# A change to a kernel

A Trainium2 kernel in raw Bass. Each change is traced through the code before it is run; then its result is given, and at the end why.

## The inputs

From the reference program:

~~~python
D_MODEL = 1024
BATCH = 1
SEQ = 512
DEPTH = 2
CHUNK = 64
EPS = 1e-6
ROPE_THETA = 10000.0
A_WIDTH = 512
A_GROUPS = 4
A_GROUP_DIM = A_WIDTH // A_GROUPS
A_BLOCK = 128
B_HEADS = 4
B_HEAD_DIM = 128
B_WIDTH = B_HEADS * B_HEAD_DIM
IDX_HEADS = 8
IDX_DIM = 64
TOPK_MAX = 256
Q_BLOCK = 128
SPLIT_SIZES = (A_WIDTH, A_WIDTH, A_WIDTH,
               B_WIDTH, B_WIDTH, B_WIDTH, B_WIDTH,
               IDX_HEADS * IDX_DIM, IDX_DIM, IDX_HEADS,
               D_MODEL, D_MODEL)
IN_WIDTH = sum(SPLIT_SIZES)
kernel_name = "hybrid_gmlp_dsa_gated_trunk"
_drawn_inputs = setup_inputs
def setup_inputs(seed: int = 0) -> dict:
    key = jax.random.key(seed)
    ks = jax.random.split(key, 16)
    f32 = jnp.float32
    nrm = lambda k, shape, scale: jax.random.normal(k, shape, f32) * scale
    return {
        "x": jax.random.normal(ks[0], (BATCH, SEQ, D_MODEL), f32),
        "norm_g": 1.0 + nrm(ks[1], (DEPTH, D_MODEL), 0.02),
        "w_in": nrm(ks[2], (DEPTH, D_MODEL, IN_WIDTH), D_MODEL ** -0.5),
        "gate_b": nrm(ks[3], (DEPTH, 2, D_MODEL), 0.02),
        "a_ln_g": 1.0 + nrm(ks[4], (DEPTH, A_WIDTH), 0.02),
        "a_ln_b": nrm(ks[5], (DEPTH, A_WIDTH), 0.02),
        "a_ws": nrm(ks[6], (DEPTH, A_GROUPS, A_BLOCK, A_BLOCK), A_BLOCK ** -0.5),
        "a_bs": 1.0 + nrm(ks[7], (DEPTH, A_GROUPS, A_BLOCK), 0.02),
        "q_norm_g": 1.0 + nrm(ks[8], (DEPTH, B_HEAD_DIM), 0.02),
        "k_norm_g": 1.0 + nrm(ks[9], (DEPTH, B_HEAD_DIM), 0.02),
        "w_oa": nrm(ks[10], (DEPTH, A_WIDTH, D_MODEL), A_WIDTH ** -0.5),
        "w_ob": nrm(ks[11], (DEPTH, B_WIDTH, D_MODEL), B_WIDTH ** -0.5),
        "w_out": nrm(ks[12], (DEPTH, D_MODEL, D_MODEL), D_MODEL ** -0.5),
    }
def setup_inputs(seed=0):
    import zlib
    import numpy as np
    out = dict(_drawn_inputs(seed))
    spreads = {}
    factors = {'norm_g': 3.473,
     'gate_b': 8.0,
     'a_ln_g': 8.0,
     'a_ln_b': 8.0,
     'a_bs': 8.0,
     'q_norm_g': 8.0,
     'k_norm_g': 8.0}
    for name, (base, spread) in spreads.items():
        noise = np.random.default_rng([zlib.crc32(name.encode()), seed]).standard_normal(out[name].shape)
        drawn = base * np.exp(spread * noise) if base else spread * noise
        out[name] = __import__('jax').numpy.asarray(drawn.astype(out[name].dtype))
    for name, factor in factors.items():
        out[name] = (out[name] * factor).astype(out[name].dtype)
    return out
~~~

## The kernel

This version passes the check below. Parts that the changes do not touch are left out, as marked.

~~~python
from contextlib import ExitStack
import concourse.bass as bass
import numpy as np
from concourse import mybir
from concourse.alu_op_type import AluOpType as ALU
F32 = mybir.dt.float32
F32R = mybir.dt.float32r
ACT = mybir.ActivationFunctionType
AX = mybir.AxisListType
P = 128
DEPTH, SEQ, D = 2, 512, 1024
CHUNK = 64
EPS = 1e-6
ROPE_THETA = 10000.0
A_WIDTH, A_GROUPS = 512, 4
HEADS, DH = 4, 128
IH, ID = 8, 64
TOPK = min(256, SEQ // 4)
SPLITS = dict(u=A_WIDTH, va=A_WIDTH, za=A_WIDTH, q=HEADS * DH, k=HEADS * DH, vb=HEADS * DH, zb=HEADS * DH,
              iq=IH * ID, ik=ID, iw=IH, ga=D, gb=D)
COL = dict(zip(SPLITS, np.cumsum([0] + list(SPLITS.values())[:-1]).tolist()))
IN_WIDTH = sum(SPLITS.values())
TILES = SEQ // P
ORDER = [1, 0, 3, 2]
assert TOPK >= P
KD = D // P
W512 = 512
SMALL = ID + IH
INDEX = IH * ID + SMALL
ROT_I = (IH + 1) * ID
ATT_SCALE = DH ** -0.5
IDX_SCALE = ID ** -0.5 * IH ** -0.5
FILL = -(2.0 ** 126)
TAKEN = -(2.0 ** 127)
SILU_HALF = 0.5
GROUPS = [
    ("iq", "w_in", COL["iq"], 4), ("k", "w_in", COL["k"], 4), ("q", "w_in", COL["q"], 4),
    ("vb", "w_in", COL["vb"], 4), ("va", "w_in", COL["va"], 4), ("u", "w_in", COL["u"], 4),
    ("zb", "w_in", COL["zb"], 4), ("za", "w_in", COL["za"], 4),
    ("ga", "w_in", COL["ga"], 4), ("ga", "w_in", COL["ga"] + W512, 4),
    ("oa", "w_oa", 0, 8),
    ("gb", "w_in", COL["gb"], 4), ("gb", "w_in", COL["gb"] + W512, 4),
    ("ob", "w_ob", 0, 8),
    ("out", "w_out", 0, 14),
]
N_PARAMS = 5
TOKEN_MAJOR = {"iq", "k", "q", "vb", "va", "out"}
FIRST_JOB = np.cumsum([0] + [g[3] for g in GROUPS]).tolist()
NJOBS = FIRST_JOB[-1]
NQ = 4
RAW = 4
WARM_UP = 20
GBANKS = 3
PRODUCTS = ["a11", "a12", "s5", "s6", "s3", "s4", "a22"]
W_BLOCK = {"a11": (0, 0), "a12": (1, 0), "s5": (0, 1), "s6": (1, 1), "s3": (1, 1), "s4": (0, 1), "a22": (1, 0)}
W_ADDS = {"s5", "s3", "s4", "a22"}
W_HOME = {"a11": (0, 0), "a12": (0, 1), "s5": (1, 0), "s6": (1, 1), "s3": (0, 0), "s4": (1, 0), "a22": (1, 1)}
SUM_BANK = {"a11": (2, 1), "a12": (7, 3), "s5": (5, 6), "s6": (5, 6), "s3": (2, 1), "s4": (2, 1), "a22": (2, 1)}
OPENS = {"a11", "a12", "s5"}
GOES_TO = {"a11": (0, 0, 1), "a12": (0, 0, 1), "s5": (1, 1, -1), "s6": (0, 1, -1), "s3": (0, 1, -1), "s4": (1, 1, -1),
           "a22": (1, 0, 1)}
HALF_K = KD // 2
OUT_G = len(GROUPS) - 1
OUT_U = OUT_G * NQ
UNITS = OUT_U + 2 * len(PRODUCTS)
LATE_UNITS = [0, 1, 3, 4, 5, 6, 7, 8, 9, 10]
S6_JOB, S3_JOB, S4_JOB, BOTTOM_JOB = 3, 5, 7, 8
def jobs_of(name):
    return [FIRST_JOB[g] + j for g in range(len(GROUPS)) if GROUPS[g][0] == name for j in range(GROUPS[g][3])]
JOB_IQ, JOB_K, JOB_Q, JOB_VB, JOB_VA, JOB_U, JOB_ZB, JOB_ZA, JOB_GA, JOB_OA, JOB_GB, JOB_OB, JOB_OUT = (
    jobs_of(n) for n in ("iq", "k", "q", "vb", "va", "u", "zb", "za", "ga", "oa", "gb", "ob", "out"))
PLAIN = JOB_OUT[0]
BANK_USES = [sum(n % GBANKS == b for n in range(PLAIN)) + (b > 0) for b in range(GBANKS)]
def job_of(name, pos):
    return PLAIN + 2 * PRODUCTS.index(name) + pos
def tiles_of_job(n):
    i, pos = divmod(n - PLAIN, 2)
    name = PRODUCTS[i]
    low, half, sign = GOES_TO[name]
    return name, pos, 2 * low + 1 - pos, half, sign
TILE_DONE = {t: max(n - PLAIN + 1 for n in JOB_OUT if tiles_of_job(n)[2] == t) for t in range(TILES)}
assert [TILE_DONE[t] for t in ORDER] == [9, 10, 13, 14]
AFTER_QI = {JOB_IQ[t] + 2: t for t in range(TILES)}
AFTER_K = {JOB_K[t] + 2: t for t in range(TILES)}
AFTER_Q = {JOB_Q[t] + 2: t for t in range(TILES)}
IDX_STEPS = [(b, h) for b in range(1, TILES) for h in range(IH)]
AFTER_IDX = {6 + n // 2: [n - n % 2, n - n % 2 + 1] for n in range(len(IDX_STEPS))}
AFTER_WS = JOB_VA[2]
LN_TILES = {JOB_ZB[0]: [0, 1], JOB_ZB[1]: [2, 3]}
AFTER_MIX = {JOB_ZB[3]: [0, 1], JOB_ZA[0]: [2, 3]}
ATT_STEPS = [(h, b) for b in range(TILES) for h in range(HEADS)]
_slots = list(range(JOB_ZA[2], JOB_GA[-1] + 1)) + JOB_OA[1::2] + JOB_GB
AFTER_ATT = {_slots[i]: i for i in range(len(ATT_STEPS) + 2)}
SPLIT_YB = {JOB_GB[4]: [0, 1], JOB_GB[5]: [2], JOB_GB[6]: [3]}
assert min(SPLIT_YB) > max(AFTER_ATT)
X_AFTER = {2: [1], 3: [2], 4: [3]}
ROUNDS = TOPK // 8
TOPK_SLOTS = {10: [(1, 1)], 11: [(1, 1)], 12: [(1, 2)], 13: [(1, 2)], 14: [(1, 2)], 15: [(1, 3)], 16: [(1, 3)],
              17: [(1, 2)], 18: [(2, 3)], 19: [(2, 3)], 20: [(2, 3)], 21: [(2, 3)], 22: [(2, 3)],
              23: [(2, 1), (3, 2)], 28: [(3, 2)], 29: [(3, 1)], **{s: [(3, 1)] for s in range(32, 43)}}
class Signal:
    def __init__(self, ctx, nc, name, per_layer, seeded=True):
        self.sem, self.per = ctx.enter_context(nc.semaphore(name)), per_layer
        self.seeded = seeded
    def at(self, layer, n):
        return layer * self.per + (self.per if self.seeded else 0) + n
class Steps:
    def __init__(self, ctx, nc, name):
        self.sem, self.n, self.waited = ctx.enter_context(nc.semaphore(name)), 0, 0
    def link(self, engine, instruction):
        self.mark(instruction)
        self.join(engine)
    def mark(self, instruction):
        self.n += 1
        instruction.then_inc(self.sem, 1)
    def join(self, engine):
        if self.n > self.waited:
            engine.wait_ge(self.sem, self.n)
            self.waited = self.n
    def end_layer(self, engine):
        self.join(engine)
        engine.sem_clear(self.sem)
        self.n = self.waited = 0
def trunk(nc, x, norm_g, w_in, gate_b, a_ln_g, a_ln_b, a_ws, a_bs, q_norm_g, k_norm_g, w_oa, w_ob, w_out,
          ident, rope_cs, out):
    ctx = ExitStack()
    with ctx:
        def sb(name, shape, dt=F32, keep=ctx):
            return keep.enter_context(nc.sbuf_tensor(name, shape, dt))
        w_hi1 = sb("w_hi1", [P, KD, W512], F32R)
        with ExitStack() as early:
            index_hi = sb("index_hi", [P, KD, INDEX], F32R, keep=early)
            s_raw = sb("s_raw", [P, KD, SMALL], keep=early)
        w_hi0 = sb("w_hi0", [P, KD, W512], F32R)
        with ExitStack() as early:
# ... lines 136 to 138 left out
            with ExitStack() as inner:
                s4_hl = sb("s4_hl", [P, 2, HALF_K, SEQ // 2], F32R, keep=inner)
            with ExitStack() as inner:
                qi_t = sb("qi_t", [P, 2, IH // 2, SEQ - P], F32R, keep=inner)
                ki_hi = sb("ki_hi", [P, SEQ], F32R, keep=inner)
                ki_lo = sb("ki_lo", [P, SEQ], F32R, keep=inner)
        g_a = sb("g_a", [P, KD, SEQ])
# ... lines 146 to 164 left out
        with ExitStack() as early:
            norm_bc = sb("norm_bc", [P, D], keep=early)
            lng_bc = sb("lng_bc", [P, A_WIDTH], keep=early)
            lnb_bc = sb("lnb_bc", [P, A_WIDTH], keep=early)
# ... lines 169 to 209 left out
        bank = [ctx.enter_context(nc.psum_tensor(f"bank{i}", [P, W512], F32)) for i in range(8)]
        def sig(name, per, seeded=True):
            return Signal(ctx, nc, name, per, seeded)
        s_x0 = [ctx.enter_context(nc.semaphore(f"x_in{t}")) for t in range(TILES)]
        s_small_in = sig("small_weights_in", 16, False)
        s_norm0 = ctx.enter_context(nc.semaphore("first_norm_in"))
        s_norm = ctx.enter_context(nc.semaphore("second_norm_in"))
# ... lines 217 to 219 left out
        s_wraw = [ctx.enter_context(nc.semaphore(f"weights_raw{i}")) for i in range(RAW)]
        s_wadd = [ctx.enter_context(nc.semaphore(f"weights_added{i}")) for i in range(RAW)]
        s_whi = sig("weights_hi", UNITS)
        s_wlo = sig("weights_lo", UNITS)
        s_shi = sig("small_weights_hi", 1)
        s_slo = sig("small_weights_lo", 1)
        s_init = ctx.enter_context(nc.semaphore("tiles_initialised"))
# ... lines 227 to 263 left out
        s_ma = sig("branch_a_gated", KD)
        s_sum = sig("branches_added", KD)
        s_mhi = sig("merged_pair_hi", KD // 2)
        s_mlo = sig("merged_pair_lo", KD // 2)
        s_bhi = sig("merged_bottom_hi", 1)
        s_blo = sig("merged_bottom_lo", 1)
        s_qk = sig("scores", len(ATT_STEPS))
        s_max = sig("score_max", len(ATT_STEPS))
# ... lines 272 to 280 left out
        s_res = sig("residual_added", len(JOB_OUT))
        s_s5 = sig("s5_pair_made", HALF_K // 2)
        s_s5hi = sig("s5_pair_hi_written", HALF_K // 2)
        s_s5lo = sig("s5_pair_lo_written", HALF_K // 2)
        s_s6 = sig("s6_s3_made", 1)
        s_s4 = sig("s4_made", 1)
        s_shi3 = sig("s6_s3_s4_hi_written", 3)
        s_slo3 = sig("s6_s3_s4_lo_written", 3)
        s_out = ctx.enter_context(nc.semaphore("out_stored"))
        s_stash = sig("x_stashed_tiles_01", 16, False)
        s_stash2 = sig("x_stashed_tiles_23", 16, False)
        s_eye = ctx.enter_context(nc.semaphore("identity_in"))
        vec = Steps(ctx, nc, "vector_steps")
        act_ = Steps(ctx, nc, "scalar_steps")
        poo = Steps(ctx, nc, "gpsimd_steps")
        def seed(engine, *signals):
            for s in signals:
                engine.sem_inc(s.sem, s.per)
        block = ctx.enter_context(nc.Block())
        def block_cols(b):
            at = sum(P * (c + 1) for c in range(1, b))
            return slice(at, at + P * (b + 1))
        def weights(g):
            if g == 0:
                return index_hi[:, :, 0:W512], index_lo[:, :, 0:W512]
            return (w_hi1[:], w_lo1[:]) if g % 2 else (w_hi0[:], w_lo0[:])
        def slot_free(layer, g):
            if g >= 2:
                return s_job.at(layer, FIRST_JOB[g - 1])
            return s_job.at(layer, (job_of("s3", 1) + 1 if g == 0 else NJOBS) - NJOBS)
        def raw_slot(layer, u):
            return (layer * UNITS + u) % RAW
        def landed(layer, u):
            slot = raw_slot(layer, u)
            before = [(k, v) for k in range(layer + 1) for v in range(UNITS if k < layer else u + 1)
                      if raw_slot(k, v) == slot and unit_adds(v) == unit_adds(u)]
            return (s_wadd if unit_adds(u) else s_wraw)[slot], 16 * len(before)
        def unit_adds(u):
            return u >= OUT_U and PRODUCTS[(u - OUT_U) // 2] in W_ADDS
        def out_weights(layer, u):
            name, part = PRODUCTS[(u - OUT_U) // 2], (u - OUT_U) % 2
            low, half = W_BLOCK[name]
            row = low * HALF_K * P + 2 * part * P
            return w_out[layer:layer + 1, row:row + 2 * P, half * W512:(half + 1) * W512] \
                .rearrange("a (k p) n -> p (a k) n", p=P)
        def out_home(name):
            region, upper = W_HOME[name]
            k = slice(HALF_K * upper, HALF_K * upper + HALF_K)
            return ((w_hi1, w_lo1) if region else (w_hi0, w_lo0)), k
        def home(layer, u):
            if u < OUT_U:
                g, qt = divmod(u, NQ)
                return [w[:, 2 * qt:2 * qt + 2] for w in weights(g)], slot_free(layer, g)
            i, part = divmod(u - OUT_U, 2)
            name = PRODUCTS[i]
            pair, k = out_home(name)
            used = dict(a11=FIRST_JOB[OUT_G - 1], a12=FIRST_JOB[OUT_G - 1], s5=PLAIN, s6=PLAIN, s3=job_of("a11", 1) + 1,
                        s4=job_of("s5", 1) + 1, a22=job_of("s6", 1) + 1)[name]
            return [w[:, k.start + 2 * part:k.start + 2 * part + 2] for w in pair], s_job.at(layer, used)
        def small_view(tile, s):
            return tile[:, 2 * s:2 * s + 2].rearrange("p a (b q) -> p (a b) q", b=2)
        def top(tile, k=slice(0, HALF_K)):
            return tile[:, k, 0:SEQ // 2]
        def bottom(tile, k=slice(0, HALF_K)):
            return tile[:, k, SEQ // 2:SEQ]
        def left_operand(name):
            upper = slice(HALF_K, KD)
            return {"a11": (top(h_hi), top(h_lo)), "a12": (top(h_hi, upper), top(h_lo, upper)),
                    "a22": (bottom(h_hi, upper), bottom(h_lo, upper)), "s5": (bottom(h_hi), bottom(h_lo)),
                    "s6": (small_view(yb_hi, 0), small_view(yb_lo, 0)),
                    "s3": (small_view(yb_hi, 1), small_view(yb_lo, 1)),
                    "s4": (s4_hl[:, 0], s4_hl[:, 1])}[name]
        s4_raw = t_half[:].rearrange("p a (b q) -> p (a b) q", b=2)
        SUMS = ["s6", "s3", "s4"]
        def raw_sum(name):
            return {"s6": top(g_b, slice(HALF_K, KD)), "s3": top(g_b), "s4": s4_raw}[name]
        def quarters_in(j, engine):
            g = next(i for i in range(len(GROUPS)) if FIRST_JOB[i] <= j < FIRST_JOB[i + 1])
            if g == OUT_G:
                return [OUT_U + 4 + i for i, job in enumerate(LATE_UNITS) if job == j - PLAIN]
            slots = [0, 1, 2, 2] if GROUPS[g][3] == NQ else dict(scalar=[0, 1, 2, 3], vector=[1, 2, 4, 5])[engine]
            return [NQ * (g + 1) + qt for qt in range(NQ) if slots[qt] == j - FIRST_JOB[g]]
        @block.sync
        def _(sp):
            def x_in(i):
                t = ORDER[i]
                sp.dma_start(x_sb[:, t, :], x[t * P:(t + 1) * P, :]).then_inc(s_x0[i], 16)
            x_in(0)
            for layer in range(DEPTH):
                for u in range(UNITS):
                    g, qt = divmod(u, NQ)
                    if layer == 0:
                        for i in X_AFTER.get(u, []):
                            x_in(i)
                    if unit_adds(u):
                        continue
                    if layer > 0 or u >= RAW:
                        sp.wait_ge(s_wlo.sem, s_wlo.at(layer, u - RAW + 1))
                    slot = raw_slot(layer, u)
                    if u >= OUT_U:
                        part = out_weights(layer, u)
                    else:
                        name, matrix, col, _ = GROUPS[g]
                        src = dict(w_in=w_in, w_oa=w_oa, w_ob=w_ob)[matrix][layer:layer + 1]
                        if matrix in ("w_oa", "w_ob"):
                            part = src[:, qt * P:(qt + 1) * P, :].rearrange("a p (c n) -> (a p) c n", c=2)
                        else:
                            part = src[:, 2 * qt * P:(2 * qt + 2) * P, col:col + W512] \
                                .rearrange("a (k p) n -> p (a k) n", p=P)
                    sp.dma_start(w_raw[:, slot], part).then_inc(s_wraw[slot], 16)
            for name in ("a12", "s3", "s4", "a22"):
                for pos in range(2):
                    n = job_of(name, pos)
                    _, _, t, half, _ = tiles_of_job(n)
                    cols = slice(half * W512, (half + 1) * W512)
                    sp.wait_ge(s_res.sem, s_res.at(DEPTH - 1, n - PLAIN + 1))
                    sp.dma_start(out[t * P:(t + 1) * P, cols], x_sb[:, t, cols]).then_inc(s_out, 16)
            sp.wait_ge(s_out, 16 * 2 * TILES)
        @block.gpsimd
        def _(pool):
            seed(pool, s_xg, s_cos)
            for layer in range(DEPTH):
                l = slice(layer, layer + 1)
                pool.wait_ge(s_mlo.sem, s_mlo.at(layer, 0))
                pool.wait_ge(s_blo.sem, s_blo.at(layer, 0))
                pool.wait_ge(s_s5lo.sem, s_s5lo.at(layer, 0))
                pool.wait_ge(s_slo3.sem, s_slo3.at(layer, 0))
                if layer:
                    pool.dma_start(norm_bc[:], norm_g[layer]).then_inc(s_norm, 16)
                pool.dma_start(s_raw[:], w_in[l, :, COL["ik"]:COL["ik"] + SMALL]
                               .rearrange("a (k p) n -> p (a k) n", p=P)).then_inc(s_small_in.sem, 16)
                pool.wait_ge(s_xn.sem, s_xn.at(layer, 1))
                pool.dma_start(rope[:], rope_cs).then_inc(s_rope.sem, 16)
                for dst, src in ((kg_bc, k_norm_g), (qg_bc, q_norm_g)):
                    pool.dma_start(dst[:], src[l].to_broadcast([P, dst.shape[1]])).then_inc(s_kq.sem, 16)
                parameters = [
                    (lng_bc, a_ln_g[l].to_broadcast([P, A_WIDTH])),
                    (lnb_bc, a_ln_b[l].to_broadcast([P, A_WIDTH])),
                    (bs_bc, a_bs[l].rearrange("a (g i) -> a g i", g=A_GROUPS).to_broadcast([P, A_GROUPS, P])),
                    (ws_raw, a_ws[l].rearrange("a g i j -> i (a g) j")),
                    (gate_raw, gate_b[l].rearrange("a p c -> (a p) c"))]
                pool.wait_ge(s_xn.sem, s_xn.at(layer, 2))
                pool.wait_ge(s_res.sem, s_res.at(layer, 0))
                for t in range(TILES):
                    pool.wait_ge(s_x0[t], 16)
                stash = out.rearrange("(t p) d -> p t d", p=P)
                pool.dma_start(stash[:, 0:2], x_sb[:, 0:2]).then_inc(s_stash.sem, 16)
                pool.wait_ge(s_kq.sem, s_kq.at(layer, 32))
                pool.wait_ge(s_rope.sem, s_rope.at(layer, 16))
                def times_cos(n, tile, heads, dim, cos):
                    pool.wait_ge(s_rot.sem, s_rot.at(layer, n))
                    nc.gpsimd.tensor_tensor(
                        rope_a[:, 0:heads * dim].rearrange("p (h d) -> p h d", h=2 * heads),
                        tile.rearrange("p (h d) -> p h d", h=2 * heads),
                        cos.unsqueeze(1).to_broadcast([P, 2 * heads, dim // 2]), ALU.mult).then_inc(s_cos.sem, 1)
                for n in range(TILES):
                    pool.wait_ge(s_stage.sem, s_stage.at(layer, n + 1))
                    b = ORDER[n]
                    first = 0 if b else IH
                    times_cos(n, stage[:, n % 2, first * ID:ROT_I], IH + 1 - first, ID, ci[:, b])
                for n in range(2 * TILES):
                    g_bc = kg_bc if n < TILES else qg_bc
                    tile = stage[:, (TILES + n) % 2, 0:HEADS * DH].rearrange("p (h d) -> p h d", h=HEADS)
                    pool.wait_ge(s_rinv.sem, s_rinv.at(layer, n + 1))
                    poo.link(pool, nc.gpsimd.tensor_tensor(
                        tile, tile, rstd[:, HEADS * n:HEADS * n + HEADS].unsqueeze(2).to_broadcast([P, HEADS, DH]),
                        ALU.mult))
                    nc.gpsimd.tensor_tensor(tile, tile, g_bc[:].unsqueeze(1).to_broadcast([P, HEADS, DH]),
                                            ALU.mult).then_inc(s_xg.sem, 1)
                    pool.wait_ge(s_xg.sem, s_xg.at(layer, n + 1))
                    times_cos(TILES + n, stage[:, (TILES + n) % 2, 0:HEADS * DH], HEADS, DH, cq[:, n % TILES])
                    if n == 0:
                        pool.dma_start(stash[:, 2:4], x_sb[:, 2:4]).then_inc(s_stash2.sem, 16)
                    if n < N_PARAMS:
                        dst, src = parameters[n]
                        pool.dma_start(dst[:], src).then_inc(s_par.sem, 16)
                pool.wait_ge(s_yblo.sem, s_yblo.at(layer, HEADS))
                pool.wait_ge(s_stash.sem, s_stash.at(layer, 16))
                pool.wait_ge(s_stash2.sem, s_stash2.at(layer, 16))
                pool.dma_start(x_sb[:], out.rearrange("(t p) d -> p t d", p=P)).then_inc(s_xback.sem, 16)
                for u in range(OUT_U, UNITS):
                    if unit_adds(u):
                        slot = raw_slot(layer, u)
                        pool.wait_ge(s_wlo.sem, s_wlo.at(layer, u - RAW + 1))
                        pool.dma_start(w_raw[:, slot], out_weights(layer, u), accum_op=ALU.add) \
                            .then_inc(s_wadd[slot], 16)
                poo.end_layer(pool)
        @block.tensor
        def _(pe):
            seed(pe, s_job, s_xt, s_rott, s_idxp, s_wst, s_mix, s_qk, s_pt, s_pv)
            pe.wait_ge(s_eye, 16)
            def transpose_x(layer, t):
                pe.wait_ge(s_xn.sem, s_xn.at(layer, t + 1))
                if t >= 2:
                    pe.wait_ge(s_hlo.sem, s_hlo.at(layer, 2 * (t - 1)))
                for half in range(2):
                    dst = bank[3 + 2 * (t % 2) + half]
                    for k in range(4):
                        kk = 4 * half + k
                        last = nc.tensor.transpose(dst[:, k * P:(k + 1) * P], xn[:, t % 2, kk * P:(kk + 1) * P], eye[:])
                    last.then_inc(s_xt.sem, 1)
            def transpose_rotated(layer, n):
                pe.wait_ge(s_rot.sem, s_rot.at(layer, n + 1))
                if n == 0:
                    pe.wait_ge(s_hlo.sem, s_hlo.at(layer, 2 * TILES))
                else:
                    pe.wait_ge(s_rotc.sem, s_rotc.at(layer, n))
                if 1 <= n <= TILES:
                    pe.wait_ge(s_ilo.sem, s_ilo.at(layer, n))
                index = n < TILES
                for c in range(0 if index and ORDER[n] == 0 else 4):
                    last = nc.tensor.transpose(bank[5][:, c * P:(c + 1) * P], rot[:, c * P:(c + 1) * P], eye[:])
                if index:
                    last = nc.tensor.transpose(bank[6][:, 0:P], rot[:, IH * ID:IH * ID + 2 * ID], eye[:])
                last.then_inc(s_rott.sem, 1)
            def index_logits(layer, n):
                b, h = IDX_STEPS[n]
                if n < 2:
                    pe.wait_ge(s_ilo.sem, s_ilo.at(layer, TILES))
                else:
                    pe.wait_ge(s_relu.sem, s_relu.at(layer, n - 1))
                dst, q = bank[3 + n % 2][:, 0:P * (b + 1)], qi_t[:, h % 2, h // 2, (b - 1) * P:b * P]
                nc.tensor.matmul(dst, q, ki_lo[:, 0:P * (b + 1)], start=True, stop=False)
                nc.tensor.matmul(dst, q, ki_hi[:, 0:P * (b + 1)], start=False, stop=True).then_inc(s_idxp.sem, 1)
            def transpose_ws(layer):
                pe.wait_ge(s_par.sem, s_par.at(layer, 16 * N_PARAMS))
                pe.wait_ge(s_rotc.sem, s_rotc.at(layer, 3 * TILES))
                for g in range(A_GROUPS):
                    last = nc.tensor.transpose(bank[5][:, g * P:(g + 1) * P], ws_raw[:, g], eye[:])
                last.then_inc(s_wst.sem, 1)
            def mix(layer, g):
                if g == 0:
                    pe.wait_ge(s_ln.sem, s_ln.at(layer, TILES))
                    pe.wait_ge(s_wsc.sem, s_wsc.at(layer, 1))
                    pe.wait_ge(s_wsz.sem, s_wsz.at(layer, 1))
                    pe.wait_ge(s_relu.sem, s_relu.at(layer, len(IDX_STEPS)))
                for n in range(TILES):
                    last = nc.tensor.matmul(bank[3 + g][:, n * P:(n + 1) * P], v_a[:, n, g * P:(g + 1) * P],
                                            ws_t[:, g], start=True, stop=True)
                last.then_inc(s_mix.sem, 1)
            def attend(layer, i):
                if i >= 2:
                    h, b = ATT_STEPS[i - 2]
                    pe.wait_ge(s_ptc.sem, s_ptc.at(layer, i - 1))
                    if h == 0 and b:
                        pe.wait_ge(s_yb.sem, s_yb.at(layer, b))
                    for c in range(b + 1):
                        last = nc.tensor.matmul(bank[7][:, h * P:(h + 1) * P], v_b[:, c, h * DH:(h + 1) * DH],
                                                probs_t[:, c * P:(c + 1) * P], start=(c == 0), stop=(c == b))
                    last.then_inc(s_pv.sem, 1)
                if 1 <= i <= len(ATT_STEPS):
                    h, b = ATT_STEPS[i - 1]
                    pe.wait_ge(s_prob.sem, s_prob.at(layer, i))
                    if i >= 2:
                        pe.wait_ge(s_ptc.sem, s_ptc.at(layer, i - 1))
                    for c in range(b + 1):
                        last = nc.tensor.transpose(bank[5][:, c * P:(c + 1) * P],
                                                   probs[:, (i - 1) % 2, c * P:(c + 1) * P], eye[:])
                    last.then_inc(s_pt.sem, 1)
                if i < len(ATT_STEPS):
                    h, b = ATT_STEPS[i]
                    if i == 0:
                        pe.wait_ge(s_um.sem, s_um.at(layer, A_GROUPS))
                    if i >= 2:
                        pe.wait_ge(s_max.sem, s_max.at(layer, i - 1))
                    nc.tensor.matmul(bank[3 + i % 2][:, 0:P * (b + 1)], q_t[:, h, b * P:(b + 1) * P],
                                     k_t[:, h, 0:P * (b + 1)], start=True, stop=True).then_inc(s_qk.sem, 1)
            def three_pass(dst, pairs, ready=None):
                for n, (s_h, s_l, m_h, m_l) in enumerate(pairs):
                    if ready:
                        ready(n)
                    nc.tensor.matmul(dst, s_h, m_l, start=(n == 0), stop=False)
                    nc.tensor.matmul(dst, s_l, m_h, start=False, stop=False)
                    last = nc.tensor.matmul(dst, s_h, m_h, start=False, stop=(n == len(pairs) - 1))
                return last
            def out_job(layer, n):
                name, pos, t, half, _ = tiles_of_job(n)
                dst = bank[SUM_BANK[name][pos]]
                tok = slice((1 - pos) * P, (2 - pos) * P)
                if name == "a11":
                    b = SUM_BANK[name][pos]
                    pe.wait_ge(s_free[b].sem, s_free[b].at(layer, BANK_USES[b] - 1))
                elif name == "a12":
                    pe.wait_ge(s_yb.sem, s_yb.at(layer, TILES))
                elif name != "s5":
                    before = dict(s6="s5", s3="a11", s4="s3", a22="s4")[name]
                    pe.wait_ge(s_res.sem, s_res.at(layer, job_of(before, pos) - PLAIN + 1))
                (w_hi, w_lo), w_k = out_home(name)
                a_hi, a_lo = left_operand(name)
                for k in range(HALF_K):
                    if pos == 0 and k % 2 == 0:
                        pe.wait_ge(s_wlo.sem, s_wlo.at(layer, OUT_U + 2 * PRODUCTS.index(name) + k // 2 + 1))
                    if name == "a11":
                        pe.wait_ge(s_mlo.sem, s_mlo.at(layer, k // 2 + 1))
                    elif name == "a12":
                        pe.wait_ge(s_mlo.sem, s_mlo.at(layer, (HALF_K + k) // 2 + 1))
                    elif name == "s5":
                        pe.wait_ge(s_s5lo.sem, s_s5lo.at(layer, k // 2 + 1))
                    elif name == "a22":
                        pe.wait_ge(s_blo.sem, s_blo.at(layer, 1))
                    elif name in SUMS and k == 0:
                        pe.wait_ge(s_slo3.sem, s_slo3.at(layer, SUMS.index(name) + 1))
                    wk, first = w_k.start + k, k == 0 and name in OPENS
                    nc.tensor.matmul(dst[:], a_hi[:, k, tok], w_lo[:, wk], start=first, stop=False, skip_group_check=True)
                    nc.tensor.matmul(dst[:], a_lo[:, k, tok], w_hi[:, wk], start=False, stop=False, skip_group_check=True)
                    last = nc.tensor.matmul(dst[:], a_hi[:, k, tok], w_hi[:, wk], start=False, stop=(k == HALF_K - 1),
                                            skip_group_check=True)
                last.then_inc(s_job.sem, 1)
            def job(layer, g, j):
# ... lines 590 to 602 left out
                    def ready(k):
                        if j == 0:
                            pe.wait_ge(s_wlo.sem, s_wlo.at(layer, NQ * g + k + 1))
                            pe.wait_ge(done.sem, done.at(layer, k + 1))
                else:
# ... lines 608 to 614 left out
                    def ready(k):
                        if j == 0 and k % 2 == 0:
                            pe.wait_ge(s_wlo.sem, s_wlo.at(layer, NQ * g + k // 2 + 1))
                last = three_pass(dst[:], pairs, ready)
                last.then_inc(s_job.sem, 1)
            def index_job(layer, t):
                tok, half = slice(ORDER[t] * P, (ORDER[t] + 1) * P), INDEX // 2
                pe.wait_ge(s_free[t % GBANKS].sem, s_free[t % GBANKS].at(layer, t // GBANKS))
                def products(dst, first, k, width=half):
                    for n, (h, w) in enumerate(((h_hi, index_lo), (h_lo, index_hi), (h_hi, index_hi))):
                        last = nc.tensor.matmul(dst[:, 0:width], h[:, k, tok], w[:, k, first:first + width],
                                                start=(k == 0 and n == 0), stop=(k == KD - 1 and n == 2))
                    return last
                if ORDER[t] == 0:
                    for k in range(KD):
                        if k % (KD // 2) == 0:
                            pe.wait_ge(s_hlo.sem, s_hlo.at(layer, 2 * t + k // (KD // 2) + 1))
                        if k == KD // 2 and t + 1 < TILES:
                            transpose_x(layer, t + 1)
                        last = products(bank[t % GBANKS], IH * ID, k, SMALL)
                    last.then_inc(s_job.sem, 1)
                    return
                for ks in ((range(KD // 2), range(KD // 2, KD)) if t == 0 else (range(KD),)):
                    for k in ks:
                        if k % (KD // 2) == 0:
                            pe.wait_ge(s_hlo.sem, s_hlo.at(layer, 2 * t + k // (KD // 2) + 1))
                        if k == KD // 2 and t + 1 < TILES and (t or not layer):
                            transpose_x(layer, t + 1)
                        if t == 0 and k % 2 == 0:
                            pe.wait_ge(s_wlo.sem, s_wlo.at(layer, k // 2 + 1))
                        products(bank[t % GBANKS], 0, k)
# ... lines 646 to 648 left out
                    for k in ks:
                        if t == 2 and k == KD // 2:
                            transpose_rotated(layer, 0)
                        last = products(bank[7], half, k)
# ... lines 653 to 655 left out
            transpose_x(0, 0)
            for layer in range(DEPTH):
                for g in range(len(GROUPS)):
                    for j in range(GROUPS[g][3]):
                        n = FIRST_JOB[g] + j
                        if n >= NJOBS - 2 and layer + 1 < DEPTH:
                            transpose_x(layer + 1, n - NJOBS + 2)
                        if g == 0:
# ... lines 664 to 683 left out
        def _(act):
            seed(act, s_whi, s_shi, s_xstd, s_hhi, s_small, s_stage, s_rotc, s_relu, s_va, s_u, s_wsc,
                 s_lnstd, s_tanh, s_yahi, s_ga, s_gb, s_mhi, s_exp, s_ptc, s_ybhi, s_bhi, s_s5hi, s_shi3, *s_free)
            act.dma_start(eye[:], ident).then_inc(s_eye, 16)
            act.dma_start(norm_bc[:], norm_g[0]).then_inc(s_norm0, 16)
            nc.scalar.preload_act_table(ACT.Sqrt)
            def rounded(layer, u):
                (hi, _), free = home(layer, u)
                sem, value = landed(layer, u)
                act.wait_ge(sem, value)
                act.wait_ge(s_job.sem, free)
                nc.scalar.activation(hi, w_raw[:, raw_slot(layer, u)], ACT.Copy).then_inc(s_whi.sem, 1)
            def merged_hi(layer, pair):
                act.wait_ge(s_sum.sem, s_sum.at(layer, 2 * pair + 2))
                k = slice(2 * pair, 2 * pair + 2)
                nc.scalar.activation(top(h_hi, k), top(g_b, k), ACT.Copy, scale=0.5).then_inc(s_mhi.sem, 1)
            def bottom_hi(layer):
                k = slice(HALF_K, KD)
                act.wait_ge(s_sum.sem, s_sum.at(layer, KD))
                nc.scalar.activation(bottom(h_hi, k), bottom(g_b, k), ACT.Copy, scale=0.5).then_inc(s_bhi.sem, 1)
            def s5_rounded(layer, pair):
                act.wait_ge(s_s5.sem, s_s5.at(layer, pair + 1))
                k = slice(2 * pair, 2 * pair + 2)
                nc.scalar.activation(bottom(h_hi, k), bottom(g_b, k), ACT.Copy, scale=0.5).then_inc(s_s5hi.sem, 1)
            def sum_rounded(layer, name):
                if name == "s6":
                    act.wait_ge(s_s6.sem, s_s6.at(layer, 1))
                    act.wait_ge(s_job.sem, s_job.at(layer, JOB_OB[-1] + 1))
                if name == "s4":
                    act.wait_ge(s_s4.sem, s_s4.at(layer, 1))
                nc.scalar.activation(left_operand(name)[0], raw_sum(name), ACT.Copy,
                                     scale=-0.5 if name == "s3" else 0.5).then_inc(s_shi3.sem, 1)
            def root(layer, dst, src, scale=1.0):
                return nc.scalar.activation(dst, src, ACT.Sqrt, bias=eps[:], scale=scale)
            def head_std(layer, n, src):
                c = HEADS * n
                for h in range(HEADS):
                    act_.mark(nc.scalar.activation(bank[7][:, h * DH:(h + 1) * DH], src[:, h * DH:(h + 1) * DH], ACT.Square,
                                                   scale=DH ** -0.5, accum_out=ms[:, c + h:c + h + 1]))
                act_.join(act)
                act_.mark(root(layer, std[:, c:c + HEADS], ms[:, c:c + HEADS]))
            def evacuate(layer, n):
# ... lines 726 to 729 left out
                if n in JOB_IQ:
# ... lines 731 to 734 left out
                    if ORDER[t] == 0:
                        act_.mark(nc.scalar.activation(stage[:, t % 2, IH * ID:INDEX], src[:, 0:SMALL], ACT.Copy))
                    else:
                        half = INDEX // 2
# ... lines 739 to 809 left out
            def beside(layer, n):
# ... lines 811 to 828 left out
                if n in AFTER_ATT:
                    i = AFTER_ATT[n]
                    if i >= 1 and i <= len(ATT_STEPS):
                        b = ATT_STEPS[i - 1][1]
                        w = P * (b + 1)
# ... lines 834 to 866 left out
            def x_std(layer, t):
                c = 2 * TILES * HEADS + t
                act.wait_ge(s_res.sem, s_res.at(layer, TILE_DONE[ORDER[t]] - len(JOB_OUT)))
                act.wait_ge(s_x0[t], 16)
                if t == 0:
                    act.wait_ge(s_max.sem, s_max.at(layer, 0))
                act_.link(act, nc.scalar.activation(score[:, 0:D], x_sb[:, ORDER[t]], ACT.Square, scale=D ** -0.5,
                                                    accum_out=ms[:, c:c + 1]))
                root(layer, std[:, c:c + 1], ms[:, c:c + 1]).then_inc(s_xstd.sem, 1)
            def h_rounded(layer, t):
                used = job_of("s3", 1) if ORDER[t] < TILES // 2 else JOB_OUT[-1]
                act.wait_ge(s_job.sem, s_job.at(layer, used + 1 - NJOBS))
                for half in range(2):
                    act.wait_ge(s_xt.sem, s_xt.at(layer, 2 * t + half + 1))
                    nc.scalar.activation(h_hi[:, 4 * half:4 * half + 4, ORDER[t] * P:(ORDER[t] + 1) * P],
                                         bank[3 + 2 * (t % 2) + half][:].rearrange("p (c q) -> p c q", c=4),
                                         ACT.Copy).then_inc(s_hhi.sem, 1)
            act.wait_ge(s_init, 1)
            x_std(0, 0)
            for layer in range(DEPTH):
                if layer == 0:
                    rounded(layer, 0)
                    h_rounded(layer, 0)
                    rounded(layer, 1)
                    x_std(layer, 1)
                act.wait_ge(s_small_in.sem, s_small_in.at(layer, 16))
                nc.scalar.activation(index_hi[:, :, W512:INDEX], s_raw[:], ACT.Copy).then_inc(s_shi.sem, 1)
                if layer == 0:
                    rounded(layer, 2)
# ... lines 896 to 899 left out
                for n in range(NJOBS):
                    if n + 1 < TILES and (n or not layer):
                        h_rounded(layer, n + 1)
                    for u in quarters_in(n, "scalar"):
# ... lines 904 to 909 left out
                    beside(layer, n)
                    if layer + 1 < DEPTH:
                        if n == JOB_OUT[9]:
                            nc.scalar.preload_act_table(ACT.Sqrt)
# ... lines 914 to 927 left out
        def _(dve):
            seed(dve, s_wlo, s_slo, s_ilo, s_ghalf, s_xn, s_hlo, s_rinv, s_rot, s_idx, s_wsz, s_lnv, s_ln, s_um, s_zused,
                 s_ya, s_yalo, s_ma, s_sum, s_mlo, s_max, s_prob, s_yb, s_yblo, s_res, s_blo, s_s5, s_s5lo, s_s6, s_s4, s_slo3)
            vec.mark(nc.vector.memset(diag[:], 0.0))
            vec.join(dve)
# ... lines 933 to 937 left out
            def remainder(layer, u):
                dve.wait_ge(s_whi.sem, s_whi.at(layer, u + 1))
                (hi, lo), _ = home(layer, u)
                nc.vector.tensor_tensor(lo, w_raw[:, raw_slot(layer, u)], hi.bitcast(F32), ALU.subtract) \
                    .then_inc(s_wlo.sem, 1)
            def rotate(layer, n, dst, tile, heads, dim, sin):
                w, half = heads * dim, dim // 2
                src = tile[:, 0:w].rearrange("p (h d) -> p h d", h=heads)
                b = rope_b[:, 0:w].rearrange("p (h d) -> p h d", h=heads)
                first, second, sine = slice(0, half), slice(half, dim), sin.unsqueeze(1).to_broadcast([P, heads, half])
                vec.mark(nc.vector.scalar_tensor_tensor(b[:, :, first], src[:, :, second], -1.0, sine, ALU.mult, ALU.mult))
                vec.mark(nc.vector.tensor_tensor(b[:, :, second], src[:, :, first], sine, ALU.mult))
                vec.join(dve)
                dve.wait_ge(s_cos.sem, s_cos.at(layer, n + 1))
                return nc.vector.tensor_tensor(dst, rope_a[:, 0:w], rope_b[:, 0:w], ALU.add)
# ... lines 953 to 970 left out
            def index_remainder(layer, t):
                dve.wait_ge(s_rotc.sem, s_rotc.at(layer, t + 1))
                b = ORDER[t]
                four, col = bank[5][:].rearrange("p (c q) -> p c q", c=4), slice((b - 1) * P, b * P)
                for odd in range(2 if b else 0):
                    part, other = (slice(ID * o, ID * o + ID) for o in (odd, 1 - odd))
                    vec.mark(nc.vector.tensor_tensor(qi_t[other, odd, :, col], four[part],
                                                     qi_t[part, odd, :, col].bitcast(F32), ALU.subtract))
                col = slice(b * P, (b + 1) * P)
                vec.link(dve, nc.vector.tensor_tensor(ki_lo[:, col], bank[6][:, 0:P], ki_hi[:, col].bitcast(F32),
                                                      ALU.subtract))
                dve.sem_inc(s_ilo.sem, 1)
# ... lines 983 to 997 left out
            def topk_round(b, r):
                s = score[:, block_cols(b)]
                vec.link(dve, nc.vector.max(top8[:], s))
                vec.link(dve, nc.vector.match_replace(s, top8[:], s, TAKEN))
                if r == ROUNDS - 1:
                    vec.link(dve, nc.vector.tensor_scalar(s, s, TAKEN, FILL, ALU.not_equal, ALU.mult))
            def attention_scale(layer, i):
                w = P * (ATT_STEPS[i][1] + 1)
                dve.wait_ge(s_exp.sem, s_exp.at(layer, i + 1))
                vec.link(dve, nc.vector.reciprocal(row_inv[:, i:i + 1], row_sum[:, i:i + 1]))
                nc.vector.tensor_scalar(probs[:, i % 2, 0:w], probs[:, i % 2, 0:w], row_inv[:, i:i + 1], None,
                                        ALU.mult).then_inc(s_prob.sem, 1)
            def attention_max(layer, i):
                b = ATT_STEPS[i][1]
                w = P * (b + 1)
                mask = score[:, block_cols(b)] if b else diag[:]
                dve.wait_ge(s_qk.sem, s_qk.at(layer, i + 1))
                if i >= 2:
                    dve.wait_ge(s_pt.sem, s_pt.at(layer, i - 1))
                vec.link(dve, nc.vector.tensor_tensor_reduce(
                    out=probs[:, i % 2, 0:w], in0=bank[3 + i % 2][:, 0:w], in1=mask, scale=1.0, scalar=2 * FILL,
                    op0=ALU.add, op1=ALU.max, accum_out=row_max[:, i:i + 1]))
                nc.vector.tensor_scalar(neg_max[:, i:i + 1], row_max[:, i:i + 1], -ATT_SCALE, None,
                                        ALU.mult).then_inc(s_max.sem, 1)
            def merged_lo(layer, pair):
                k = slice(2 * pair, 2 * pair + 2)
                dve.wait_ge(s_mhi.sem, s_mhi.at(layer, pair + 1))
                nc.vector.scalar_tensor_tensor(top(h_lo, k), top(g_b, k), 0.5, top(h_hi, k).bitcast(F32),
                                               ALU.mult, ALU.subtract).then_inc(s_mlo.sem, 1)
            def bottom_lo(layer):
                k = slice(HALF_K, KD)
                dve.wait_ge(s_bhi.sem, s_bhi.at(layer, 1))
                nc.vector.scalar_tensor_tensor(bottom(h_lo, k), bottom(g_b, k), 0.5, bottom(h_hi, k).bitcast(F32),
                                               ALU.mult, ALU.subtract).then_inc(s_blo.sem, 1)
            def s4_sum(layer):
                dve.wait_ge(s_sum.sem, s_sum.at(layer, HALF_K))
                nc.vector.tensor_tensor(s4_raw, top(g_b), bottom(g_b), ALU.subtract).then_inc(s_s4.sem, 1)
            def s5_sum(layer, pair):
                k, d = (slice(first + 2 * pair, first + 2 * pair + 2) for first in (0, HALF_K))
                dve.wait_ge(s_s4.sem, s_s4.at(layer, 1))
                dve.wait_ge(s_sum.sem, s_sum.at(layer, HALF_K + 2 * pair + 2))
                nc.vector.tensor_tensor(bottom(g_b, k), bottom(g_b, d), bottom(g_b, k), ALU.subtract) \
                    .then_inc(s_s5.sem, 1)
            def s3_s6_sums(layer):
                upper = slice(HALF_K, KD)
                dve.wait_ge(s_s5.sem, s_s5.at(layer, HALF_K // 2))
                dve.wait_ge(s_mlo.sem, s_mlo.at(layer, KD // 2))
                vec.link(dve, nc.vector.tensor_tensor(top(g_b), bottom(g_b), top(g_b), ALU.add))
                nc.vector.tensor_tensor(top(g_b, upper), top(g_b), top(g_b, upper), ALU.subtract) \
                    .then_inc(s_s6.sem, 1)
            def s5_remainder(layer, pair):
                k = slice(2 * pair, 2 * pair + 2)
                dve.wait_ge(s_s5hi.sem, s_s5hi.at(layer, pair + 1))
                nc.vector.scalar_tensor_tensor(bottom(h_lo, k), bottom(g_b, k), 0.5, bottom(h_hi, k).bitcast(F32),
                                               ALU.mult, ALU.subtract).then_inc(s_s5lo.sem, 1)
            def sum_remainder(layer, name):
                hi, lo = left_operand(name)
                dve.wait_ge(s_shi3.sem, s_shi3.at(layer, SUMS.index(name) + 1))
                nc.vector.scalar_tensor_tensor(lo, raw_sum(name), -0.5 if name == "s3" else 0.5, hi.bitcast(F32),
                                               ALU.mult, ALU.subtract).then_inc(s_slo3.sem, 1)
            def evacuate(layer, n):
                src, free = bank[n % GBANKS], s_free[n % GBANKS]
# ... lines 1060 to 1100 left out
                elif n in JOB_OB:
# ... lines 1102 to 1105 left out
                    dve.sem_inc(free.sem, 1)
                    nc.vector.tensor_tensor(g_b[:, d], g_b[:, d], g_a[:, d], ALU.add).then_inc(s_sum.sem, 1)
                    if d >= 2 and d % 2 == 0:
                        merged_lo(layer, d // 2 - 1)
                    if d == HALF_K - 1:
                        s4_sum(layer)
                    if d == KD - 2:
# ... lines 1113 to 1130 left out
            def ln_apply(layer, t):
                tile = v_a[:, t]
                vec.link(dve, nc.vector.tensor_scalar(tile, tile, mv[:, t, 0:1], ln_rstd[:, t:t + 1],
                                                      ALU.subtract, ALU.mult))
                vec.link(dve, nc.vector.tensor_tensor(tile, tile, lng_bc[:], ALU.mult))
                nc.vector.tensor_tensor(tile, tile, lnb_bc[:], ALU.add).then_inc(s_ln.sem, 1)
            def beside(layer, n):
# ... lines 1138 to 1163 left out
                if n in AFTER_ATT:
                    i = AFTER_ATT[n]
                    if i < len(ATT_STEPS):
                        attention_max(layer, i)
                    if i >= 2 and ATT_STEPS[i - 2][0] == HEADS - 1:
                        b = ATT_STEPS[i - 2][1]
                        dve.wait_ge(s_pv.sem, s_pv.at(layer, i - 1))
# ... lines 1171 to 1179 left out
            def x_normalised(layer, t):
                c = 2 * TILES * HEADS + t
                dve.wait_ge(s_xstd.sem, s_xstd.at(layer, t + 1))
                vec.link(dve, nc.vector.reciprocal(rstd[:, c:c + 1], std[:, c:c + 1]))
                if t >= 2:
                    dve.wait_ge(s_xt.sem, s_xt.at(layer, 2 * (t - 1)))
                nc.vector.scalar_tensor_tensor(xn[:, t % 2], x_sb[:, ORDER[t]], rstd[:, c:c + 1], norm_bc[:],
                                               ALU.mult, ALU.mult).then_inc(s_xn.sem, 1)
            def h_remainder(layer, t):
                for half in range(2):
                    dve.wait_ge(s_hhi.sem, s_hhi.at(layer, 2 * t + half + 1))
                    dst = slice(4 * half, 4 * half + 4), slice(ORDER[t] * P, (ORDER[t] + 1) * P)
                    nc.vector.tensor_tensor(h_lo[:, dst[0], dst[1]],
                                            bank[3 + 2 * (t % 2) + half][:].rearrange("p (c q) -> p c q", c=4),
                                            h_hi[:, dst[0], dst[1]].bitcast(F32), ALU.subtract) \
                        .then_inc(s_hlo.sem, 1)
            def first_tile(layer):
                dve.wait_ge(s_norm if layer else s_norm0, 16)
                x_normalised(layer, 0)
            first_tile(0)
            for layer in range(DEPTH):
                if layer == 0:
                    remainder(layer, 0)
                    h_remainder(layer, 0)
                    remainder(layer, 1)
                dve.wait_ge(s_shi.sem, s_shi.at(layer, 1))
                nc.vector.tensor_tensor(index_lo[:, :, W512:INDEX], s_raw[:], index_hi[:, :, W512:INDEX].bitcast(F32),
                                        ALU.subtract).then_inc(s_slo.sem, 1)
                if layer == 0:
# ... lines 1209 to 1212 left out
                def topk(n):
                    for b, count in TOPK_SLOTS.get(n, []):
                        for _ in range(count):
                            topk_round(b, done[b])
                            done[b] += 1
                for n in range(NJOBS):
                    if n + 1 < TILES and (n or not layer):
                        h_remainder(layer, n + 1)
                    if n + 2 < TILES:
# ... lines 1222 to 1236 left out
                    if n == JOB_OUT[BOTTOM_JOB]:
                        bottom_lo(layer)
                    if n >= 1 and n - 1 in JOB_IQ + JOB_K + JOB_Q:
                        rotated(layer, n - 1)
                    if layer + 1 < DEPTH:
                        if n == JOB_OUT[10]:
                            first_tile(layer + 1)
# ... lines 1244 to 1261 left out
def rope_tables(dim):
    inv = (ROPE_THETA ** (-np.arange(0, dim, 2, dtype=np.float64) / dim)).astype(np.float32)
    ang = np.arange(SEQ, dtype=np.float32)[:, None] * inv[None, :]
    cos, sin = np.cos(ang), np.sin(ang)
    lay = lambda a: a.reshape(TILES, P, dim // 2).transpose(1, 0, 2)
    return lay(cos), lay(sin)
def kernel(x, norm_g, w_in, gate_b, a_ln_g, a_ln_b, a_ws, a_bs, q_norm_g, k_norm_g, w_oa, w_ob, w_out):
    import concourse.bacc as bacc
    from concourse.bass_utils import run_bass_kernel_spmd
    gate = np.asarray(gate_b).reshape(DEPTH, 2, KD, P).transpose(0, 3, 1, 2).reshape(DEPTH, P, 2 * KD)
    norm_g = np.broadcast_to(np.asarray(norm_g)[:, None, :], (DEPTH, P, D))
    arrays = dict(x=np.asarray(x).reshape(SEQ, D), norm_g=norm_g, w_in=w_in, gate_b=gate, a_ln_g=a_ln_g,
                  a_ln_b=a_ln_b, a_ws=a_ws, a_bs=np.asarray(a_bs).reshape(DEPTH, A_GROUPS * P), q_norm_g=q_norm_g,
                  k_norm_g=k_norm_g, w_oa=w_oa, w_ob=w_ob, w_out=w_out, ident=np.eye(P, dtype=np.float32),
                  rope_cs=np.concatenate([*rope_tables(DH), *rope_tables(ID)], axis=2))
    arrays = {k: np.ascontiguousarray(v) for k, v in arrays.items()}
    nc = bacc.Bacc("TRN2", target_bir_lowering=False, num_devices=1)
    aps = {k: nc.dram_tensor(f"in_{k}", v.shape, F32, kind="ExternalInput").ap() for k, v in arrays.items()}
    out = nc.dram_tensor("out", (SEQ, D), F32, kind="ExternalOutput").ap()
# ... lines 1281 to 1284 left out
~~~

## The check

Each version is built for the chip and then run in the instruction-level simulator with its race detector on. The run must end, and the outputs must be finite and agree with the reference within bounds. A version can fail by a data race, a semaphore race, a deadlock, NaN or inf, wrong values, a read of memory that it has not written, or a refusal by the build. The simulator fills memory that was never written with NaN and refuses most reads of bytes that still belong to an earlier tile.

## Change 1, to the kernel above

~~~diff
--- before.py
+++ after.py
@@ -399,16 +399,13 @@
         @block.gpsimd
         def _(pool):
             seed(pool, s_xg, s_cos)
+            def small_weights(layer):
+                pool.dma_start(s_raw[:], w_in[layer:layer + 1, :, COL["ik"]:COL["ik"] + SMALL]
+                               .rearrange("a (k p) n -> p (a k) n", p=P)).then_inc(s_small_in.sem, 16)
             for layer in range(DEPTH):
                 l = slice(layer, layer + 1)
-                pool.wait_ge(s_mlo.sem, s_mlo.at(layer, 0))
-                pool.wait_ge(s_blo.sem, s_blo.at(layer, 0))
-                pool.wait_ge(s_s5lo.sem, s_s5lo.at(layer, 0))
-                pool.wait_ge(s_slo3.sem, s_slo3.at(layer, 0))
-                if layer:
-                    pool.dma_start(norm_bc[:], norm_g[layer]).then_inc(s_norm, 16)
-                pool.dma_start(s_raw[:], w_in[l, :, COL["ik"]:COL["ik"] + SMALL]
-                               .rearrange("a (k p) n -> p (a k) n", p=P)).then_inc(s_small_in.sem, 16)
+                if layer == 0:
+                    small_weights(0)
                 pool.wait_ge(s_xn.sem, s_xn.at(layer, 1))
                 pool.dma_start(rope[:], rope_cs).then_inc(s_rope.sem, 16)
                 for dst, src in ((kg_bc, k_norm_g), (qg_bc, q_norm_g)):
@@ -459,6 +456,13 @@
                 pool.wait_ge(s_stash2.sem, s_stash2.at(layer, 16))
                 pool.dma_start(x_sb[:], out.rearrange("(t p) d -> p t d", p=P)).then_inc(s_xback.sem, 16)
                 for u in range(OUT_U, UNITS):
+                    if u == OUT_U + 8 and layer + 1 < DEPTH:
+                        pool.wait_ge(s_sum.sem, s_sum.at(layer, KD))
+                        small_weights(layer + 1)
+                    if u == UNITS - 2 and layer + 1 < DEPTH:
+                        pool.wait_ge(s_s5lo.sem, s_s5lo.at(layer, HALF_K // 2))
+                        pool.wait_ge(s_slo3.sem, s_slo3.at(layer, 2))
+                        pool.dma_start(norm_bc[:], norm_g[layer + 1]).then_inc(s_norm, 16)
                     if unit_adds(u):
                         slot = raw_slot(layer, u)
                         pool.wait_ge(s_wlo.sem, s_wlo.at(layer, u - RAW + 1))
~~~

### Trace

1. Hunks in order.
 - Hunk 1 defines `small_weights(layer)`, the same DMA of `w_in` columns into `s_raw`, adding 16 to `s_small_in`. It removes four waits at the top of each layer (`s_mlo`, `s_blo`, `s_s5lo`, `s_slo3`, each `.at(layer, 0)`), and the layer-1 `norm_bc` DMA. Only layer 0 loads `s_raw` there.
 - Hunk 2 is in the loop over `OUT_U..UNITS-1`. At `u == OUT_U + 8` with layer 0 the pool waits for `s_sum` at KD and loads layer 1's `s_raw`. At `u == UNITS - 2` it waits for `s_s5lo` (2) and `s_slo3` (2) and loads layer 1's `norm_bc`, adding 16 to `s_norm`.

2. Values of the removed waits. The signals are seeded, so `at(0, 0)` equals the seed alone and `at(1, 0)` is the seed plus all of layer 0. In layer 0 the waits guarded nothing beyond the seed; the first `s_raw` write follows no earlier user of those bytes. In layer 1 they meant `s_mlo` = 8, `s_blo` = 2, `s_s5lo` = 4, `s_slo3` = 6. The moved DMAs therefore need a new guard.

3. Who owns the bytes of `s_raw`? `index_hi` is 8*584*4 = 18688 bytes and `s_raw` 8*72*4 = 2304, so `s_raw` covers offsets 18688 to 20992 from the start of the early stack. `w_hi0` takes 0 to 16384 of the same space and misses `s_raw`. `g_a` follows at 16384 once the second early stack closes: it covers 16384 to 32768, so `s_raw` lies in `g_a[:, 1]` and `g_a[:, 2]`. Lines 136 to 138, which allocate ahead of `s4_hl`, are left out.

4. Is `g_a` dead when layer 1's `s_raw` arrives? The last use shown is `nc.vector.tensor_tensor(g_b[:, d], g_b[:, d], g_a[:, d], ALU.add).then_inc(s_sum.sem, 1)`, for d = 0, a middle d = 4, and d = 7. `s_sum.at(0, KD)` is 8 + 8 = 16, reached only by the d = 7 add. VectorE is strict FIFO by the Trainium skill's TensorE page, and these increments sit on the adds themselves, so d = 1 and d = 2 have finished. The new wait closes the `g_a` overlap.

5. Could `s_raw` overlap `s4_hl`, which TensorE still reads in out jobs 10 and 11? `s4_hl` sits behind lines 136 to 138. The old pool code gives evidence: before it wrote `s_raw` it had waited for `s_slo3` at 3, which means `s4_hl` was written, but for no `s_job` count after the s4 products. Its last weight wait, for u = UNITS - 1, is `s_wlo` up to unit OUT_U + 9, part 1 of s3. Nothing ordered the old DMA behind TensorE's s4 reads, and that version passes under the race detector. So the two regions must be disjoint. The same reasoning does not cover a tile of lines 136 to 138 that is dead before slo3 3 but live after sum 8; no printed line names such a tile.

6. The old readers of `s_raw` itself are ACT's copy to `index_hi[:, :, W512:INDEX]`, which raises `s_shi`, and VectorE's subtraction, which waits for `s_shi` and precedes the layer's `s_sum` adds on VectorE. Both are over before `s_sum` = 16. Completion arithmetic: `s_small_in.at(0, 16)` is 16 and `at(1, 16)` is 32; the second DMA is issued long after the first wait was met, so the two DMAs never fill one count together.

7. Bytes under `norm_bc`. It is [P, 1024] fp32, 4096 bytes, the first tile of an early stack with `lng_bc` and `lnb_bc`. What follows in that place is on lines 169 to 209, left out. The removed waits are the end marks for readers of `g_b`: `merged_lo`, `bottom_lo`, `s5_remainder` and `sum_remainder`. An overlay of `g_b[:, 0:2]` fits them, though the printed lines do not prove it.

8. On that overlay, which accesses of `g_b[:, 0:2]` remain? The top half has `merged_hi`/`merged_lo`, `s4_sum`, the write in `s3_s6_sums`, and then the s3 rounding and remainder. The bottom half has `s4_sum`, `s5_sum`, `s3_s6_sums` and the s5 rounding and remainder.
 - `s_slo3.at(0, 2)` = 3 + 2 = 5: s6 and s3 remainders done, as `SUMS = ["s6", "s3", "s4"]`. ACT's read for s3 precedes through `s_shi3`.
 - `s_s5lo.at(0, 2)` = 2 + 2 = 4: both s5 pairs done, ACT's reads through `s_s5hi`.
 - `s3_s6_sums` itself waits for `s_mlo` at 4, so the merged reads are earlier.
 
 The dropped `s_blo` concerns `bottom(g_b, slice(HALF_K, KD))`, rows 4 to 7, outside `0:2`. The dropped third `s_slo3` concerns `s4_raw`, a view of `t_half`, not `g_b`. The two kept counts cover this overlay exactly. Were `norm_bc` over `t_half` (also 4096 bytes) the s4 read would be unguarded, but then the old `s_mlo` and `s_s5lo` waits would have no purpose.

9. What do the later layer-1 DMAs lose? `rope`, `kg_bc` and `qg_bc` follow `s_xn.at(1, 1)`. That increment comes from `first_tile(1)`, called at `n == JOB_OUT[10]` on VectorE, after `bottom_lo` at job 8 and, with `S4_JOB` = 7, after the s4 remainder. The call of the latter is on a left-out line. The FIFO of VectorE thus carries the four removed conditions into `s_xn`, and `lng_bc`, `lnb_bc` and the others follow further on.

10. Is there a cycle? Before u = OUT_U + 8 the pool has issued the s5 adds at +4 and +5. `s_sum` = 16 needs the gb and ob jobs, whose weights come from `sync`; the out units rounded by then are +0 to +3. s3's units (+8, +9) are rounded at out jobs 5 and 6 by `LATE_UNITS`, after `JOB_OB[-1]`. No return dependence.
 At u = +12 the pool has issued s3 and s4. The s3 remainder is made from `g_b` around job 5, while ACT asks for a22's weights at jobs 9 and 10. So `s_slo3` = 5 precedes any need of the held-back DMA. VectorE's `s_norm` wait is at job 10, when that load has no unmet condition. No hang.

11. Adds in between. `s_wadd` order is still s5, s3, s4, a22 and each keeps its `s_wlo.at(layer, u - RAW + 1)` wait, so slots and counts in `landed` are untouched. The two inserted DMAs use other semaphores and other destinations, and plain fp32 loads by GpSimd are the legal form already in use. `s_norm` gets 16 once, in layer 0's trip, and VectorE waits for 16 in layer 1. In the last layer `layer + 1 < DEPTH` is false, so no index runs past the weights.

12. `norm_bc` in layer 0: its readers are the four `x_normalised` calls, all long before `s_slo3` = 5 on VectorE. Layer 1 reads it only behind `s_norm`. No stale gain is possible.

13. Forecast. No printed line leads to a fault. The riskiest new access is the early `norm_bc` load, closed on the likely overlay by `pool.wait_ge(s_slo3.sem, s_slo3.at(layer, 2))` with `s_s5lo` at 2; next is `s_raw` over `g_a`, closed by `s_sum` at KD. The remaining doubt is a data race through the left-out allocations. A pass is expected.

Verdict before the run: it passes the check (chance of passing: 82 in 100).

### Result

The version passed the check. It also gave the right result on a Trainium2 chip.

## Why change 1 passed

A near version failed with a data race:

~~~text
RaceCondition: Single-core race (core 0)
READ(g_a) without proper synchronization with prior op WRITE(s_raw) that updates small_weights_in to 32, but this READ only waited on small_weights_in >= 16. The prior op is SDMA packets on SWDGE queue 0 (qPoolDynamic) engines 0,1,2,3,4,5,6,7,8,9,10,11,12,13,14,15 (#12 on engine 0).
Prior Instruction I-413 :  PL DMACopy out=[dt.float32@s_raw_set:[[576, 128], [72, 8], [1, 72]]] in=[dt.float32@in_w_in_set+6369280:[[6216, 128], [795648, 8], [1, 72]]] queue=qPoolDynamic mode=Copy oob_is_err=True cce_op=AluOpType.bypass single_packet=False ant_dge_precooked=False  update:S[small_weights_in]+=16
[cut]
~~~

From that version to this one:

~~~diff
--- before.py
+++ after.py
@@ -456,7 +456,8 @@
                 pool.wait_ge(s_stash2.sem, s_stash2.at(layer, 16))
                 pool.dma_start(x_sb[:], out.rearrange("(t p) d -> p t d", p=P)).then_inc(s_xback.sem, 16)
-                if layer + 1 < DEPTH:
-                    small_weights(layer + 1)
                 for u in range(OUT_U, UNITS):
+                    if u == OUT_U + 8 and layer + 1 < DEPTH:
+                        pool.wait_ge(s_sum.sem, s_sum.at(layer, KD))
+                        small_weights(layer + 1)
                     if u == UNITS - 2 and layer + 1 < DEPTH:
                         pool.wait_ge(s_s5lo.sem, s_s5lo.at(layer, HALF_K // 2))
~~~

The tightest place is layer 1's early load of `s_raw`. `s_raw` begins 8·584·4 = 18688 bytes into space that is later reused. `w_hi0` takes 16384 of those bytes, so the 2304 bytes of `s_raw` fall in `g_a` at bytes 2304 to 4608, in rows 1 and 2. The last printed readers of those rows are VectorE's adds of `g_a` into `g_b`, each with `.then_inc(s_sum.sem, 1)`.

The new line `pool.wait_ge(s_sum.sem, s_sum.at(layer, KD))` asks for 8 + 8 = 16 in layer 0: the seed gives 8 and all eight adds must supply the rest.

The near version called `small_weights(layer + 1)` before the loop, with `s_yblo` and the two stash waits as its nearest waits, none of which counts those adds. Its message names READ(`g_a`) against WRITE(`s_raw`), the DMA taking `small_weights_in` to 32. The reader had waited only for 16, layer 0's load. The reading instruction is cut; it is likely one of those adds.

The rule, from the code and the message: a DMA into reused bytes whose last reader is on another engine needs to wait for a semaphore raised by that reader, or by work that is ordered after that reader.

`norm_bc` moves behind `s_s5lo` = 4 and `s_slo3` = 5. That matches an overlay on `g_b` rows 0 and 1, but the allocation is left out, so this is likely only.

The trace in hindsight. The forecast was right. Steps 3 and 4 decided it: they placed `s_raw` in `g_a` rows 1 and 2 and closed the overlap with `s_sum` at 16, the pair the near run reports. Steps 7 and 8 guess the overlay of `norm_bc` on `g_b`. Step 5 infers that `s_raw` and `s4_hl` are disjoint from the older version passing. Step 9 leans on a left-out call for the s4 remainder. The simulator pass settles that its race detector found nothing under `norm_bc` or in the left-out tiles, and that the added waits of step 10 close no cycle; it does not show which tile lies under `norm_bc`. The chip run gave the right result.

To carry over. When a load for the next layer is moved earlier into bytes that another tile reuses, compute which rows it overlays and check that the new wait counts the last reader of those rows, since the waits at the old place may have covered them.
